# A change to a kernel

A Trainium2 kernel in Tile for eight cores. Each change is traced through the code before it is run; then its result is given, and at the end why.

## The inputs

From the reference program:

~~~python
D_MODEL = 2048
BATCH = 1
SEQ = 1024
DEPTH = 1
CHUNK = 64
Q_BLOCK = 128
N_MIXERS = 4
BRANCH = D_MODEL
EPS = 1e-6
NEG_INF = -1e30
DIFF_V_DIM = 256
DIFF_HEADS = BRANCH // DIFF_V_DIM
DIFF_QK_DIM = DIFF_V_DIM // 2
BAND_HEAD_DIM = 64
BAND_HEADS = BRANCH // BAND_HEAD_DIM
BAND_PAST_CHUNKS = 8
BAND_PAST = BAND_PAST_CHUNKS * CHUNK
BAND_LEN = BAND_PAST + CHUNK
REL_CLIP = 256
FOX_HEAD_DIM = 128
FOX_HEADS = BRANCH // FOX_HEAD_DIM
POOL_WINDOWS = (2, 4, 8, 16)
POOL_GROUP = BRANCH // len(POOL_WINDOWS)
kernel_name = "hybrid_interleaved_streaming_encoder"
_drawn_inputs = setup_float32
def setup_float32(seed: int = 0) -> dict:
    key = jax.random.key(0)
    ks = jax.random.split(key, 24)
    f32 = jnp.float32
    def nrm(k, shape, scale):
        return jax.random.normal(k, shape, f32) * scale
    D, W = D_MODEL, BRANCH
    return {
        "x": nrm(ks[0], (BATCH, SEQ, D), 1.0),
        "c": nrm(ks[1], (BATCH, D), 1.0),
        "ada_w": nrm(ks[2], (DEPTH, D, 3 * D), 0.5 * D ** -0.5),
        "ada_b": nrm(ks[3], (DEPTH, 3 * D), 0.02),
        "norm_pre": 1.0 + nrm(ks[4], (DEPTH, D), 0.05),
        "norm_post": 1.0 + nrm(ks[5], (DEPTH, D), 0.05),
        "diff_w_in": nrm(ks[6], (D, 4 * W), D ** -0.5),
        "diff_w_out": nrm(ks[7], (W, D), W ** -0.5),
        "diff_lambda_q1": nrm(ks[8], (DIFF_QK_DIM,), 0.1),
        "diff_lambda_k1": nrm(ks[9], (DIFF_QK_DIM,), 0.1),
        "diff_lambda_q2": nrm(ks[10], (DIFF_QK_DIM,), 0.1),
        "diff_lambda_k2": nrm(ks[11], (DIFF_QK_DIM,), 0.1),
        "diff_subln": 1.0 + nrm(ks[12], (DIFF_V_DIM,), 0.05),
        "band_w_in": nrm(ks[13], (D, 4 * W), D ** -0.5),
        "band_w_out": nrm(ks[14], (W, D), W ** -0.5),
        "band_rel_bias": nrm(ks[15], (BAND_HEADS, 2 * REL_CLIP + 1), 0.5),
        "fox_w_in": nrm(ks[16], (D, 4 * W + FOX_HEADS), D ** -0.5),
        "fox_w_out": nrm(ks[17], (W, D), W ** -0.5),
        "fox_forget_bias": 2.0 + nrm(ks[18], (FOX_HEADS,), 0.5),
        "pool_w_in": nrm(ks[19], (D, 2 * W), D ** -0.5),
        "pool_w_out": nrm(ks[20], (W, D), W ** -0.5),
        "pool_group_w": nrm(ks[21], (len(POOL_WINDOWS), POOL_GROUP, POOL_GROUP), POOL_GROUP ** -0.5),
        "pool_scale": 1.0 + nrm(ks[22], (W,), 0.1),
    }
def setup_float32(seed=0):
    import zlib
    import numpy as np
    out = dict(_drawn_inputs(seed))
    spreads = {}
    factors = {'norm_pre': 3.249,
     'norm_post': 3.669,
     'diff_lambda_q1': 6.293,
     'diff_lambda_k1': 8.0,
     'diff_lambda_q2': 6.444,
     'diff_lambda_k2': 5.28,
     'diff_subln': 4.149}
    for name, (base, spread) in spreads.items():
        noise = np.random.default_rng([zlib.crc32(name.encode()), seed]).standard_normal(out[name].shape)
        drawn = base * np.exp(spread * noise) if base else spread * noise
        out[name] = __import__('jax').numpy.asarray(drawn.astype(out[name].dtype))
    for name, factor in factors.items():
        out[name] = (out[name] * factor).astype(out[name].dtype)
    return out
def setup_inputs():
    return {k: jnp.asarray(v).astype(jnp.bfloat16) for k, v in setup_float32(0).items()}
~~~

## The kernel

This version passes the check below. Lines that stand in the diff are not repeated here, as marked.

~~~python
from contextlib import ExitStack
import concourse.bass as bass
from concourse import mybir
from concourse.libnrt import PhysicalAddress, get_dma_mask_from_physical, logical_to_physical_core_id
ALL = [list(range(8))]
ACT = mybir.ActivationFunctionType
ALU = mybir.AluOpType
AX = mybir.AxisListType
BF = mybir.dt.bfloat16
F32 = mybir.dt.float32
D = 2048
S = 1024
KT = 16
EPS = 1e-6
LAMBDA_INIT = 0.8 - 0.6
QK_SCALE = 128 ** -0.5
def input_shard_spec():
    eight = ("core_a", "core_b", "hbm")
    return {"c": (None, eight), "ada_w": (None, eight, None)}
def kernel(tc, ins, outs):
    nc = tc.nc
    out = outs[0]
    x = ins["x"][0]
    ada_w = ins["ada_w"][0]
    ada_b = ins["ada_b"]
    w_in = ins["diff_w_in"]
    w_out = ins["diff_w_out"]
    with ExitStack() as ctx:
        const = ctx.enter_context(tc.sbuf_pool(name="const", bufs=1))
        big = ctx.enter_context(tc.sbuf_pool(name="big", bufs=1))
        wk = ctx.enter_context(tc.sbuf_pool(name="wk", bufs=2))
        st = ctx.enter_context(tc.sbuf_pool(name="st", bufs=4))
        early_ctx = ExitStack()
        early = early_ctx.enter_context(tc.sbuf_pool(name="early", bufs=1))
        ps_acc = ctx.enter_context(tc.psum_pool(name="ps_acc", bufs=2))
        ps_s = ctx.enter_context(tc.psum_pool(name="ps_s", bufs=2))
        ps_o = ctx.enter_context(tc.psum_pool(name="ps_o", bufs=2))
        def acc(shape, dt, name):
            return ps_acc.tile(shape, dt, name=name, tag="acc")
        def spb(shape, dt, name):
# ... lines 41 to 47 stand in the diff
            out=ident[:], in_=ident[:], pattern=[[-1, 128]], compare_op=ALU.not_equal,
            fill=1.0, base=0, channel_multiplier=1)
        half = const.tile([128, 1], F32, name="half")
# ... lines 51 to 66 stand in the diff
        AC = 512
        for n in range(0, 2 * D, AC):
            nc.sync.dma_start(out=ada[:, :, n:n + AC], in_=aw[:, :, n:n + AC])
# ... lines 70 to 80 stand in the diff
        nc.scalar.activation(th[:], csp[:], ACT.Tanh, scale=0.5)
# ... lines 82 to 108 stand in the diff
        selg = const.tile([68, 4, 1], F32, name="selg")
        nc.vector.tensor_reduce(selg[:, :, 0], ident[0:68, 0:68].rearrange("p (m g) -> p g m", g=4), axis=AX.X,
# ... lines 111 to 245 stand in the diff
        ls = const.tile([1, 2], F32, name="ls")
        nc.vector.reduce_sum(ls[:], lprod[:], axis=AX.X)
        le = const.tile([1, 2], F32, name="le")
        nc.scalar.activation(le[:], ls[:], ACT.Exp)
        lam1 = const.tile([1, 1], F32, name="lam1")
        nc.vector.tensor_tensor(lam1[:], le[:, 1:2], le[:, 0:1], ALU.subtract)
        nc.vector.tensor_scalar(lam1[:], lam1[:], -LAMBDA_INIT, None, ALU.add)
        lamp = ob([128, 1], F32, "lamp")
        nc.tensor.matmul(lamp[:], lhsT=onesf[:], rhs=lam1[:], start=True, stop=True)
        neglam = const.tile([128, 1], F32, name="neglam")
# ... lines 256 to 263 stand in the diff
            nc.tensor.matmul(gpp[g * 32:(g + 1) * 32, :], lhsT=ones[:, 0:32],
                             rhs=rows[:, 768 + g * 512:768 + (g + 1) * 512],
# ... lines 266 to 290 stand in the diff
            evac_z(t, p[:, 256:512])
        def proj_qk(b):
            for m in (0, 2, 1, 3):
                p = acc([128, 512], F32, "pqk")
                g, mm = divmod(m, 2)
                for k in range(KT):
                    nc.tensor.matmul(p[:], lhsT=w_sb[:, k, g, mm * 128:(mm + 1) * 128],
                                     rhs=hT[:, b * 32:(b + 1) * 32, :, k],
                                     start=(k == 0), stop=(k == KT - 1))
                nc.scalar.activation(qkT[:, m, b * 512:(b + 1) * 512], p[:], ACT.Copy,
                                     scale=QK_SCALE if g == 0 else 1.0)
        def scores(i):
            nk = (i + 1) * 128
            sums = st.tile([128, 2], F32, name="sums")
            mx = st.tile([128, 2], F32, name="mx")
            P = []
            for m in range(2):
                sp = spb([128, 1024], F32, "sp")
                for c in range(0, nk, 512):
                    w = min(512, nk - c)
                    last = c + w == nk
                    nc.tensor.matmul(sp[:, c:c + w], lhsT=qkT[:, m, i * 128:(i + 1) * 128],
                                     rhs=qkT[:, 2 + m, c:c + w], start=True, stop=not last)
                    if last:
                        nc.tensor.matmul(sp[:, nk - 64:nk], lhsT=mq[:], rhs=mk[:], start=False, stop=True)
                nc.vector.tensor_reduce(mx[:, m:m + 1], sp[:, 0:nk], axis=AX.X, op=ALU.max, negate=True)
                pm = wk.tile([128, S], BF, name=f"pm{m}")
                nc.scalar.activation(pm[:, 0:nk], sp[:, 0:nk], ACT.Exp, bias=mx[:, m:m + 1],
                                     accum_out=sums[:, m:m + 1])
                P.append(pm)
            return P, sums
        def attend(i, cc, P, sums):
            nk = (i + 1) * 128
            tot = st.tile([128, 2], F32, name="tot")
            nc.vector.reciprocal(tot[:], sums[:])
            nl = st.tile([128, 1], F32, name="nl")
            nc.vector.tensor_tensor(nl[:], tot[:, 1:2], neglam[:], ALU.mult)
            nc.vector.tensor_scalar(P[1][:, 0:nk], P[1][:, 0:nk], nl[:], None, ALU.mult)
            at = P[0]
            nc.vector.scalar_tensor_tensor(at[:, 0:nk], P[0][:, 0:nk], tot[:, 0:1], P[1][:, 0:nk],
                                           ALU.mult, ALU.add)
            atp = ob([128, S], BF, "atp")
            for kb in range(i + 1):
                nc.tensor.transpose(atp[:, kb * 128:(kb + 1) * 128], at[:, kb * 128:(kb + 1) * 128], ident[:])
            aT = wk.tile([128, S], BF, name="aT")
            nc.scalar.copy(aT[:, 0:nk], atp[:, 0:nk])
            op = ob([128, 256], F32, "op")
            for kb in range(i + 1):
                nc.tensor.matmul(op[:], lhsT=aT[:, kb * 128:(kb + 1) * 128], rhs=v_sb[:, kb, :],
                                 start=(kb == 0), stop=(kb == i))
            oss = st.tile([128, 1], F32, name="oss")
            junk2 = wk.tile([128, 256], BF, name="junk2", tag="jk")
            nc.scalar.activation(junk2[:], op[:], ACT.Square, scale=1.0 / 16, accum_out=oss[:])
            nc.vector.tensor_scalar(oss[:], oss[:], EPS, None, ALU.add)
            ors = st.tile([128, 1], F32, name="ors")
            nc.gpsimd.tensor_tensor(ors[:], oss[:], half[:], ALU.pow)
            og = wk.tile([128, 256], BF, name="og", bufs=4)
            nc.vector.scalar_tensor_tensor(og[:], op[:], ors[:], zg[:, i, :], ALU.mult, ALU.mult)
            b, t = divmod(i, 2)
            n = cc.remote_dma_broadcast_einops(orecv[b][t * 16:(t + 1) * 16, :, :], og[:], remote_sem=sem_o[b],
                                               rearrange="R (S j) c -> S j R c")
            if t == 1:
                cc.wait_inc(sem_o[b], 2 * n, acquire=[orecv[b][:]])
        G = const.tile([128, 512], BF, name="G")
        def gate():
            gp = acc([128, 512], F32, "gp")
            for k in range(2):
                for q in range(4):
                    nc.tensor.matmul(gp[q * 32:(q + 1) * 32, :], lhsT=cact[:, k:k + 1].to_broadcast([128, 32]),
                                     rhs=adag[:, k, q * 512:(q + 1) * 512],
                                     start=(k == 0), stop=(k == 1), tile_position=(0, q * 32))
            grow = wk.tile([128, 512], BF, name="grow", tag="jk")
            nc.vector.tensor_copy(grow[:], gp[:])
            glow = wk.tile([128, 512], BF, name="glow", tag="jk")
            nc.vector.tensor_tensor(glow[:], gp[:], grow[:], ALU.subtract)
            for i, (src, sem) in enumerate(((grow, sem_gate), (glow, sem_gate2))):
                n = cc.remote_dma_broadcast_einops(gall[i * 32:(i + 1) * 32, :], src[::32, :], remote_sem=sem,
                                                   repeat="R p c -> S (R p) c")
                cc.wait_inc(sem, n, acquire=[gall[i * 32:(i + 1) * 32, :]])
        def gate2():
            gb = acc([128, 512], F32, "gb")
            nc.tensor.matmul(gb[:], lhsT=sel[:].rearrange("q g i -> q (g i)"), rhs=gall[:], start=True, stop=True)
            nc.vector.tensor_tensor(G[:], gb[:], gpost[:], ALU.mult)
        def out_body(b):
            orows = orecv[b][:].rearrange("p r c -> p (r c)")
            if b % 2 == 0:
                op = acc([128, KT, 32], BF, "orp")
                yp = acc([128, 512], F32, "yp")
            else:
                both = spb([128, 1024], F32, "both")
                yp = both[:, 0:512]
                op = both[:, 512:768].bitcast(BF).rearrange("p (k j) -> p k j", j=32)
            for k in range(KT):
                nc.tensor.transpose(op[:, k, :], orows[:, k * 128:(k + 1) * 128], ident[0:32, 0:32])
            oT = wk.tile([128, KT, 32], BF, name="oT")
            nc.vector.tensor_copy(oT[:], op[:])
            for k in range(KT):
                for g in range(4):
                    nc.tensor.matmul(yp[g * 32:(g + 1) * 32, :], lhsT=oT[:, k, :],
                                     rhs=wo[k // 4][:, k % 4, g * 512:(g + 1) * 512],
                                     start=(k == 0), stop=(k == KT - 1), tile_position=(0, g * 32))
            return yp
        def out_norm(b, yp):
            junk3 = wk.tile([128, 512], BF, name="junk3", tag="jk")
            yss = st.tile([128, 1], F32, name="yss")
            nc.scalar.activation(junk3[:], yp, ACT.Square, scale=D ** -0.5, accum_out=yss[:])
            yg = wk.tile([128, 512], F32, name="yg")
            nc.vector.tensor_tensor(yg[:], yp, G[:], ALU.mult)
            ssp = ob([128, 1], F32, "ssp")
            nc.tensor.matmul(ssp[:], lhsT=quad[:].rearrange("p g i -> p (g i)"), rhs=yss[:], start=True, stop=True)
            yv = st.tile([128, 1], F32, name="yv")
            nc.vector.tensor_scalar(yv[:], ssp[:], EPS, None, ALU.add)
            yrs = st.tile([128, 1], F32, name="yrs")
            nc.gpsimd.tensor_tensor(yrs[:], yv[:], half[:], ALU.pow)
            fin = every[:, b, 0, :]
            nc.vector.scalar_tensor_tensor(fin, yg[:], yrs[:], xres[:, b, :], ALU.mult, ALU.add)
        def to_rank0(bs):
            for arm in tc.SwitchCoreId([mybir.EngineType.Pool, mybir.EngineType.SP], n=512):
                rank = arm.logical % 8
                if rank == 0:
                    for b in bs:
                        cc.wait_inc(sem_f[b], arrivals, acquire=[every[:, b]])
                        write_out(b)
                else:
                    node = arm.node_id_4
                    dst = logical_to_physical_core_id(arm.logical - rank, node)
                    pa = PhysicalAddress.from_phys(dst, node_id=node)
                    mask = get_dma_mask_from_physical(arm.pa.phys, dst)
                    for b in bs:
                        cc.remote_dma(every[:, b, rank, :], every[:, b, 0, :], remote_sem=sem_f[b],
                                      pid=pa.pnc, routing_id=pa.rid, dma_engine_mask=mask)
        def write_out(b):
            for g in range(4):
                for t in range(2):
                    r0 = b * 256 + t * 128
                    p0 = g * 32 + t * 16
                    nc.sync.dma_start(
                        out=out[0, r0:r0 + 128, g * 512:(g + 1) * 512].rearrange("(r j) c -> j r c", j=16),
                        in_=every[p0:p0 + 16, b, :, :])
# ... lines 430 to 438 stand in the diff
        late = ctx.enter_context(tc.sbuf_pool(name="late", bufs=1, reuse_waits="tile"))
        wov = w_out.rearrange("(kt p) n -> p kt n", p=128)
        wo = []
        for k in range(0, KT, 4):
            wot = late.tile([128, 4, D], BF, name=f"wo{k}")
            nc.sync.dma_start(out=wot[:], in_=wov[:, k:k + 4, :])
            wo.append(wot)
        for i in range(4):
            attend(i, cc, *scores(i))
        proj_qk(1)
        gate2()
        proj_vz(4)
        s4 = scores(4)
        proj_vz(5)
        attend(4, cc, *s4)
        s5 = scores(5)
        proj_vz(6)
        attend(5, cc, *s5)
        s6 = scores(6)
        proj_vz(7)
        cc1.close()
        every = big.tile([128, 4, 8, 512], BF, name="every", tag="w_sb")
        with tc.collective(replica_groups=ALL, shared_outs=[orecv[3][:], every[:]], sems=5) as cc:
            sem_o.append(cc.sems[0])
            sem_f = cc.sems[1:5]
            attend(6, cc, *s6)
            attend(7, cc, *scores(7))
            y0 = out_body(0)
            out_norm(0, y0)
            y1 = out_body(1)
            out_norm(1, y1)
            y2 = out_body(2)
            to_rank0((0, 1))
            out_norm(2, y2)
            y3 = out_body(3)
            to_rank0((2,))
            out_norm(3, y3)
            to_rank0((3,))
~~~

## The check

Each version is built for the chip and then run in the instruction-level simulator with its race detector on. The run must end, and the outputs must be finite and agree with the reference within bounds. A version can fail by a data race, a semaphore race, a deadlock, NaN or inf, wrong values, a read of memory that it has not written, or a refusal by the build. The simulator fills memory that was never written with NaN and refuses most reads of bytes that still belong to an earlier tile. Tile gives a tile its slot at its first write; tiles of one tag take their slots in the order in which the code first writes them, while other ready work may be reordered; a deadlock over slots is found when the kernel is built.

## Change 1, to the kernel above

~~~diff
--- before.py
+++ after.py
@@ -41,7 +41,44 @@
             return ps_s.tile(shape, dt, name=name, tag="sp")
         def ob(shape, dt, name):
             return ps_o.tile(shape, dt, name=name, tag="o")
-        rows_act = nc.scalar.snap(nc.scalar.partition_id() * 16)
+        qkT = big.tile([128, 4, S], BF, name="qkT")
+        v_sb = big.tile([128, 8, 256], BF, name="v_sb")
+        zg = big.tile([128, 8, 256], BF, name="zg")
+        gs = const.tile([128, 256], BF, name="gs")
+        hT = big.tile([128, 64, 16, KT], BF, name="hT")
+        orecv = [big.tile([32, 8, 256], BF, name=f"orecv{b}") for b in range(4)]
+        xr = early.tile([128, 2, 8, KT, 16], BF, name="xr")
+        hA = early.tile([128, KT, 256], BF, name="hA")
+        mall = const.tile([128, 9, 32], F32, name="mall")
+        gall = const.tile([68, 512], BF, name="gall")
+        w_sb = big.tile([128, KT, 4, 256], BF, name="w_sb", tag="w_sb")
+        ww = w_in.rearrange("(kt p) n -> p kt n", p=128)
+        aw = ada_w.rearrange("(kt p) n -> p kt n", p=128)
+        xres = big.tile([128, 4, 512], BF, name="xres")
+        rows = early.tile([1, 512 + 256 + D], BF, name="rows")
+        adag = early.tile([128, 2, D], BF, name="adag")
+        def h_tile(t, k):
+            return hA[:, k, t * 128:(t + 1) * 128] if t < 2 else hT[:, t * 8:(t + 1) * 8, :, k]
+        def evac_v(t, p):
+            nc.vector.tensor_copy(v_sb[:, t, :], p)
+        def evac_z(t, p):
+            tz = wk.tile([128, 256], F32, name="tz")
+            nc.scalar.activation(tz[:], p, ACT.Tanh, scale=0.5)
+            sz = wk.tile([128, 256], BF, name="sz", bufs=4)
+            nc.vector.scalar_tensor_tensor(sz[:], tz[:], 1.0, p, ALU.add, ALU.mult)
+            nc.gpsimd.tensor_tensor(zg[:, t, :], sz[:], gs[:], ALU.mult)
+        def proj(t, ga, gb):
+            p = acc([128, (gb - ga) * 256], F32, "pvz")
+            for k in range(KT):
+                nc.tensor.matmul(p[:], lhsT=h_tile(t, k), rhs=w_sb[:, k, ga:gb, :],
+                                 start=(k == 0), stop=(k == KT - 1))
+            return p
+        def load_w(g, k0, k1):
+            nc.sync.dma_start(out=w_sb[:, k0:k1, g, :], in_=ww[:, k0:k1, bass.ds(c0 + g * D, 256)])
+        def after(dst, src):
+            nc.vector.tensor_copy(dst, src)
+        start = ExitStack()
+        start.enter_context(tc.manual_schedule())
         ident = const.tile([128, 128], BF, name="ident")
         nc.gpsimd.memset(ident[:], 0.0)
         nc.gpsimd.affine_select(
@@ -51,16 +88,14 @@
         nc.vector.memset(half[:], -0.5)
         ones = const.tile([1, 128], BF, name="ones")
         nc.vector.memset(ones[:], 1.0)
-        wz = const.tile([128, 512], BF, name="wz")
-        nc.vector.memset(wz[:], 0.0)
+        onesf = const.tile([1, 128], F32, name="onesf")
+        nc.vector.memset(onesf[:], 1.0)
         cs = const.tile([2, 128], BF, name="cs")
         cg = const.tile([48, 128], BF, name="cg")
         ada = early.tile([128, 2, 2 * D], BF, name="ada")
-        aw = ada_w.rearrange("(kt p) n -> p kt n", p=128)
-        w_sb = big.tile([128, KT, 4, 256], BF, name="w_sb", tag="w_sb")
-        ww = w_in.rearrange("(kt p) n -> p kt n", p=128)
         xown = early.tile([128, D], BF, name="xown")
         nc.sync.dma_start(out=cs[:], in_=ins["c"][0].rearrange("(a b) -> a b", b=128))
+        rows_act = nc.scalar.snap(nc.scalar.partition_id() * 16)
         nc.scalar.dma_start(out=xown[:], in_=x.rearrange("(t r) c -> t r c", t=8)[:, bass.ds(rows_act, 16), :])
         nc.scalar.dma_start(out=cg[0:16, :], in_=ins["norm_pre"][0].rearrange("(a b) -> a b", b=128))
         nc.scalar.dma_start(out=cg[16:48, :], in_=ada_b[0, 0:2 * D].rearrange("(a b) -> a b", b=128))
@@ -70,11 +105,15 @@
         pid = nc.sync.partition_id()
         c0 = nc.sync.snap(pid * 256)
         r16 = nc.sync.snap(pid * 16)
-        def load_w(g, k0, k1, fence):
-            if fence is not None:
-                nc.vector.tensor_copy(w_sb[0:1, k0, g, 0:1], fence)
-            nc.sync.dma_start(out=w_sb[:, k0:k1, g, :], in_=ww[:, k0:k1, bass.ds(c0 + g * D, 256)])
-        load_w(2, 0, 4, None)
+        load_w(2, 0, 4)
+        cc1 = ExitStack()
+        cc = cc1.enter_context(tc.collective(
+            replica_groups=ALL,
+            shared_outs=[xr[:], hT[:], mall[:, 0:8, :], gall[0:64, :]] + [o[:] for o in orecv[0:3]], sems=12))
+        sem_mod, sem_gate, sem_gate2, sem_h01, sem_h47 = cc.sems[0:5]
+        sem_h = cc.sems[5:7]
+        sem_x = cc.sems[7:9]
+        sem_o = list(cc.sems[9:12])
         csp = ob([128, 2], BF, "csp")
         nc.tensor.transpose(csp[:], cs[:], ident[0:2, 0:2])
         th = const.tile([128, 2], F32, name="th")
@@ -82,27 +121,151 @@
         cact = const.tile([128, 2], BF, name="cact")
         nc.vector.tensor_scalar(th[:], th[:], 0.5, 0.5, ALU.mult, ALU.add)
         nc.vector.tensor_tensor(cact[:], th[:], csp[:], ALU.mult)
-        invd = const.tile([128, 1], F32, name="invd")
-        nc.vector.tensor_scalar(invd[:], cact[:, 0:1], 0.0, 1.0 / D, ALU.mult, ALU.add)
-        rootd = const.tile([128, 1], F32, name="rootd")
-        nc.vector.tensor_scalar(rootd[:], cact[:, 0:1], 0.0, D ** -0.5, ALU.mult, ALU.add)
-        warm = acc([128, 512], F32, "warm")
-        def spin(n, dep):
-            for _ in range(n):
-                nc.tensor.matmul(warm[:], lhsT=dep, rhs=wz[:], start=True, stop=True)
-        hT = big.tile([128, 64, 16, KT], BF, name="hT")
-        orecv = [big.tile([32, 8, 256], BF, name=f"orecv{b}") for b in range(4)]
-        xr = early.tile([128, 2, 8, KT, 16], BF, name="xr")
-        mall = const.tile([128, 9, 32], F32, name="mall")
-        gall = const.tile([68, 512], BF, name="gall")
-        cc1 = ExitStack()
-        cc = cc1.enter_context(tc.collective(
-            replica_groups=ALL,
-            shared_outs=[xr[:], hT[:], mall[:, 0:8, :], gall[0:64, :]] + [o[:] for o in orecv[0:3]], sems=11))
-        sem_mod, sem_gate, sem_h47 = cc.sems[0:3]
-        sem_h23, sem_h01, sem_gate2 = cc.sems[3:6]
-        sem_x = cc.sems[6:8]
-        sem_o = list(cc.sems[8:11])
+        mq = const.tile([128, 128], BF, name="mq")
+        nc.gpsimd.memset(mq[:], 0.0)
+        nc.gpsimd.memset(mq[:, 0:64], 1.0)
+        mk = const.tile([128, 64], BF, name="mk")
+        nc.gpsimd.memset(mk[:], -1e30 / 128)
+        mp = acc([128, 32], F32, "mp")
+        def mod_cols(n0, n1):
+            for n in range(n0, n1):
+                for k in range(2):
+                    nc.tensor.matmul(mp[:, n:n + 1], lhsT=ada[:, k, n * 128:(n + 1) * 128], rhs=cact[:, k:k + 1],
+                                     start=(k == 0), stop=(k == 1))
+        mod_cols(0, 20)
+        ss = st.tile([128, 1], F32, name="ss")
+        sq = st.tile([128, 2], F32, name="sq")
+        xh = xown[:].rearrange("p (a b) -> p a b", a=2)
+        xn = early.tile([128, 2, 1024], BF, name="xn")
+        xl = early.tile([128, 2, 1024], BF, name="xl")
+        nc.scalar.activation(xl[:, 0, :], xh[:, 0, :], ACT.Square, scale=D ** -0.5, accum_out=sq[:, 0:1])
+        nc.vector.scalar_tensor_tensor(xl[:, 1, :], xh[:, 1, :], 1.0 / D, xh[:, 1, :], ALU.mult, ALU.mult,
+                                       accum_out=sq[:, 1:2])
+        nc.vector.scalar_tensor_tensor(ss[:], sq[:, 0:1], EPS, sq[:, 1:2], ALU.add, ALU.add)
+        rs = st.tile([128, 1], F32, name="rs")
+        nc.gpsimd.tensor_tensor(rs[:], ss[:], half[:], ALU.pow)
+        for q in range(2):
+            nc.vector.tensor_scalar(xn[:, q, :], xh[:, q, :], rs[:], None, ALU.mult)
+        tx = ob([128, KT, 32], BF, "tx")
+        for k in range(KT):
+            nc.tensor.transpose(tx[:, k, :], xn[0:32, k // 8, (k % 8) * 128:(k % 8) * 128 + 128], ident[0:32, 0:32])
+        mod_cols(20, 24)
+        xs = early.tile([128, 2, KT, 16], BF, name="xs")
+        def send_x(t):
+            m = cc.remote_dma_broadcast_einops(
+                xr[:, t].rearrange("p r k j -> p r (k j)"), xs[:, t].rearrange("p k j -> p (k j)"),
+                remote_sem=sem_x[t], repeat="R p c -> S p R c")
+            cc.wait_inc(sem_x[t], m, acquire=[xr[:, t]])
+        nc.vector.tensor_copy(xs[:, 0, 0:8, :], tx[:, 0:8, 0:16])
+        nc.scalar.copy(xs[:, 0, 8:16, :], tx[:, 8:16, 0:16])
+        send_x(0)
+        xp = [spb([128, 8, 128], F32, "tp") for q in range(2)]
+        cgp = ob([128, 48], BF, "cgp")
+        nc.tensor.transpose(cgp[:], cg[:], ident[0:48, 0:48])
+        npre = const.tile([128, KT], F32, name="npre")
+        nc.vector.tensor_copy(npre[:], cgp[:, 0:16])
+        nc.vector.tensor_copy(mall[:, 8, 0:16], cgp[:, 16:32])
+        nc.vector.tensor_scalar(mall[:, 8, 16:32], cgp[:, 32:48], 1.0, None, ALU.add)
+        mod_cols(24, 28)
+        mod_cols(28, 32)
+        mpart = const.tile([128, 32], F32, name="mpart")
+        def low(q):
+            nc.vector.scalar_tensor_tensor(xl[:, q, :], xh[:, q, :], rs[:], xn[:, q, :], ALU.mult, ALU.subtract)
+        def full(q):
+            for kk in range(8):
+                for i, part in enumerate((xn, xl)):
+                    nc.tensor.matmul(xp[q][:, kk, :], lhsT=part[:, q, kk * 128:(kk + 1) * 128], rhs=ident[:],
+                                     start=(i == 0), stop=(i == 1))
+        nc.vector.tensor_copy(mpart[:], mp[:])
+        n = cc.remote_dma_broadcast_einops(mall[:, 0:8, :], mpart[:], remote_sem=sem_mod, repeat="R p c -> S p R c")
+        cc.wait_inc(sem_mod, n, acquire=[mall[:, 0:8, :]])
+        after(w_sb[0:1, 4:16:4, 2, 0:1], mpart[0:1, 0:3])
+        for k in range(4, KT, 4):
+            load_w(2, k, k + 4)
+        low(0)
+        low(1)
+        full(0)
+        full(1)
+        mod = const.tile([128, 32], F32, name="mod")
+        nc.vector.tensor_reduce(mod[:], mall[:].rearrange("p r m -> p m r"), axis=AX.X, op=ALU.add)
+        bcol = mod[:, 0:16]
+        acol = const.tile([128, KT], F32, name="acol")
+        nc.vector.tensor_tensor(acol[:], mod[:, 16:32], npre[:], ALU.mult)
+        def modulate(t):
+            for k in range(KT):
+                dst = hA[:, k, t * 128:(t + 1) * 128].rearrange("p (r j) -> p r j", j=16)
+                if k % 3 == 2:
+                    nc.scalar.activation(dst, xr[:, t, :, k, :], ACT.Identity,
+                                         scale=acol[:, k:k + 1], bias=bcol[:, k:k + 1])
+                else:
+                    nc.vector.tensor_scalar(dst, xr[:, t, :, k, :], acol[:, k:k + 1], bcol[:, k:k + 1],
+                                            ALU.mult, ALU.add)
+        def send_h(ta, tb, ho, sem):
+            m = cc.remote_dma_broadcast_einops(
+                hT[:, ta * 8:tb * 8].rearrange("p (t r) j k -> p t r (j k)", r=8),
+                ho[:].rearrange("p t j k -> p t (j k)"),
+                remote_sem=sem, repeat="R p t c -> S p t R c")
+            cc.wait_inc(sem, m, acquire=[hT[:, ta * 8:tb * 8]])
+        def cols(c, n):
+            return c.unsqueeze(1).to_broadcast([128, n, c.shape[1]])
+        def own_h(ta, tb, name):
+            n = (tb - ta) * 16
+            ho = early.tile([128, tb - ta, 16, KT], BF, name=name)
+            hm = early.tile([128, 32, KT], F32, name=name + "m", tag="hm")
+            for q in range(2):
+                nc.vector.tensor_tensor(
+                    hm[:, 0:n, q * 8:(q + 1) * 8],
+                    xp[q][:, :, ta * 16:tb * 16].rearrange("p k j -> p j k"),
+                    cols(acol[:, q * 8:(q + 1) * 8], n), ALU.mult)
+            nc.vector.tensor_tensor(ho[:].rearrange("p t j k -> p (t j) k"), hm[:, 0:n], cols(bcol, n), ALU.add)
+            return ho
+        h47 = early.tile([128, 4, 16, KT], BF, name="h47")
+        def own_h47(k0, k1):
+            for k in range(k0, k1):
+                src = xp[k // 8][:, k % 8, 64:128].rearrange("p (t j) -> p t j", j=16)
+                nc.scalar.activation(h47[:, :, :, k], src, ACT.Identity, scale=acol[:, k:k + 1], bias=bcol[:, k:k + 1])
+        modulate(0)
+        nc.vector.tensor_copy(xs[:, 1, 0:8, :], tx[:, 0:8, 16:32])
+        nc.scalar.copy(xs[:, 1, 8:16, :], tx[:, 8:16, 16:32])
+        send_x(1)
+        v0 = proj(0, 2, 3)
+        h2 = own_h(2, 3, "h2")
+        send_h(2, 3, h2, sem_h[0])
+        h3 = own_h(3, 4, "h3")
+        send_h(3, 4, h3, sem_h[1])
+        after(w_sb[0:1, 0:16:8, 3, 0:1], h3[0:1, 0, 0, 0:2])
+        load_w(3, 0, 8)
+        load_w(3, 8, KT)
+        after(w_sb[0:1, 0, 1, 0:1], h3[0:1, 0, 0, 0:1])
+        load_w(1, 0, KT)
+        own_h47(0, 4)
+        modulate(1)
+        evac_v(0, v0[:])
+        v1 = proj(1, 2, 3)
+        h01 = own_h(0, 2, "h01")
+        send_h(0, 2, h01, sem_h01)
+        after(w_sb[0:1, 0, 0, 0:1], h01[0:1, 0, 0, 0:1])
+        load_w(0, 0, KT)
+        own_h47(4, KT)
+        send_h(4, 8, h47, sem_h47)
+        evac_v(1, v1[:])
+        evac_v(2, proj(2, 2, 3)[:])
+        evac_v(3, proj(3, 2, 3)[:])
+        for i, nme in enumerate(("q1", "k1", "q2", "k2")):
+            nc.sync.dma_start(out=rows[:, i * 128:(i + 1) * 128], in_=ins["diff_lambda_" + nme][:].unsqueeze(0))
+        nc.sync.dma_start(out=rows[:, 512:768], in_=ins["diff_subln"][:].unsqueeze(0))
+        nc.sync.dma_start(out=rows[:, 768:], in_=ins["norm_post"][:, :])
+        nc.sync.dma_start(out=adag[:], in_=aw[:, :, 2 * D:])
+        nc.sync.dma_start(out=gall[64:68, :], in_=ada_b[0, 2 * D:].rearrange("(a b) -> a b", b=512))
+        for g in range(4):
+            for t in range(2):
+                p0 = g * 32 + t * 16
+                nc.sync.dma_start(
+                    out=xres[p0:p0 + 16, :, :],
+                    in_=x.rearrange("(b t r) c -> t r b c", b=4, t=2)[t, bass.ds(r16, 16), :, g * 512:(g + 1) * 512])
+        for t in range(4):
+            evac_z(t, proj(t, 3, 4)[:])
+        start.close()
         quad = const.tile([128, 4, 32], F32, name="quad")
         nc.vector.tensor_reduce(quad[:, 0, :], ident[:].rearrange("p (b i) -> p i b", i=32), axis=AX.X, op=ALU.add)
         nc.vector.tensor_copy(quad[:, 1:4, :], quad[:, 0:1, :].to_broadcast([128, 3, 32]))
@@ -111,135 +274,6 @@
                                 op=ALU.add)
         sel = const.tile([68, 4, 32], BF, name="sel")
         nc.vector.tensor_copy(sel[:], selg[:].to_broadcast([68, 4, 32]))
-        mq = const.tile([128, 128], BF, name="mq")
-        nc.gpsimd.memset(mq[:], 0.0)
-        nc.gpsimd.memset(mq[:, 0:64], 1.0)
-        mk = const.tile([128, 64], BF, name="mk")
-        nc.gpsimd.memset(mk[:], -1e30 / 128)
-        ss = st.tile([128, 1], F32, name="ss")
-        sq = st.tile([128, 2], F32, name="sq")
-        xh = xown[:].rearrange("p (a b) -> p a b", a=2)
-        xn = early.tile([128, 2, 1024], BF, name="xn")
-        xl = early.tile([128, 2, 1024], BF, name="xl")
-        nc.scalar.activation(xl[:, 0, :], xh[:, 0, :], ACT.Square, scale=rootd[:], accum_out=sq[:, 0:1])
-        nc.vector.scalar_tensor_tensor(xl[:, 1, :], xh[:, 1, :], invd[:], xh[:, 1, :], ALU.mult, ALU.mult,
-                                       accum_out=sq[:, 1:2])
-        nc.vector.scalar_tensor_tensor(ss[:], sq[:, 0:1], EPS, sq[:, 1:2], ALU.add, ALU.add)
-        rs = st.tile([128, 1], F32, name="rs")
-        nc.gpsimd.tensor_tensor(rs[:], ss[:], half[:], ALU.pow)
-        mp = acc([128, 32], F32, "mp")
-        for n in range(32):
-            for k in range(2):
-                nc.tensor.matmul(mp[:, n:n + 1], lhsT=ada[:, k, n * 128:(n + 1) * 128], rhs=cact[:, k:k + 1],
-                                 start=(k == 0), stop=(k == 1))
-        mpart = const.tile([128, 32], F32, name="mpart")
-        nc.vector.tensor_copy(mpart[0:1, 0:1], rs[0:1, :])
-        nc.vector.tensor_copy(mpart[:], mp[:])
-        n = cc.remote_dma_broadcast_einops(mall[:, 0:8, :], mpart[:], remote_sem=sem_mod, repeat="R p c -> S p R c")
-        cc.wait_inc(sem_mod, n, acquire=[mall[:, 0:8, :]])
-        load_w(2, 4, KT, mpart[0:1, 0:1])
-        for q in range(2):
-            nc.vector.tensor_scalar(xn[:, q, :], xh[:, q, :], rs[:], None, ALU.mult)
-        tx = ob([128, KT, 32], BF, "tx")
-        for k in range(KT):
-            nc.tensor.transpose(tx[:, k, :], xn[0:32, k // 8, (k % 8) * 128:(k % 8) * 128 + 128], ident[0:32, 0:32])
-        xs = early.tile([128, 2, KT, 16], BF, name="xs")
-        def send_x(t):
-            if t > 0:
-                nc.vector.tensor_copy(xs[0:1, t, 0, 0:1], mpart[0:1, 0:1])
-            for q in range(2):
-                eng = nc.vector.tensor_copy if q == 0 else nc.scalar.copy
-                eng(xs[:, t, q * 8:(q + 1) * 8, :], tx[:, q * 8:(q + 1) * 8, t * 16:(t + 1) * 16])
-            m = cc.remote_dma_broadcast_einops(
-                xr[:, t].rearrange("p r k j -> p r (k j)"), xs[:, t].rearrange("p k j -> p (k j)"),
-                remote_sem=sem_x[t], repeat="R p c -> S p R c")
-            cc.wait_inc(sem_x[t], m, acquire=[xr[:, t]])
-        send_x(0)
-        send_x(1)
-        xp = []
-        for q in range(2):
-            nc.vector.scalar_tensor_tensor(xl[:, q, :], xh[:, q, :], rs[:], xn[:, q, :], ALU.mult, ALU.subtract)
-            tp = spb([128, 8, 128], F32, "tp")
-            for kk in range(8):
-                for i, part in enumerate((xn, xl)):
-                    nc.tensor.matmul(tp[:, kk, :], lhsT=part[:, q, kk * 128:(kk + 1) * 128], rhs=ident[:],
-                                     start=(i == 0), stop=(i == 1))
-            xp.append(tp)
-        cgp = ob([128, 48], BF, "cgp")
-        nc.tensor.transpose(cgp[:], cg[:], ident[0:48, 0:48])
-        npre = const.tile([128, KT], F32, name="npre")
-        nc.vector.tensor_copy(npre[:], cgp[:, 0:16])
-        nc.vector.tensor_copy(mall[:, 8, 0:16], cgp[:, 16:32])
-        nc.vector.tensor_scalar(mall[:, 8, 16:32], cgp[:, 32:48], 1.0, None, ALU.add)
-        mod = const.tile([128, 32], F32, name="mod")
-        nc.vector.tensor_reduce(mod[:], mall[:].rearrange("p r m -> p m r"), axis=AX.X, op=ALU.add)
-        bcol = mod[:, 0:16]
-        acol = const.tile([128, KT], F32, name="acol")
-        nc.vector.tensor_tensor(acol[:], mod[:, 16:32], npre[:], ALU.mult)
-        hA = early.tile([128, KT, 256], BF, name="hA")
-        def modulate(t):
-            for k in range(KT):
-                dst = hA[:, k, t * 128:(t + 1) * 128].rearrange("p (r j) -> p r j", j=16)
-                if k % 2 == 0:
-                    nc.vector.tensor_scalar(dst, xr[:, t, :, k, :], acol[:, k:k + 1], bcol[:, k:k + 1],
-                                            ALU.mult, ALU.add)
-                else:
-                    nc.scalar.activation(dst, xr[:, t, :, k, :], ACT.Identity,
-                                         scale=acol[:, k:k + 1], bias=bcol[:, k:k + 1])
-        def send_h(ta, tb, ho, sem):
-            tot = 0
-            for t in range(ta, tb):
-                tot += cc.remote_dma_broadcast_einops(
-                    hT[:, t * 8:(t + 1) * 8].rearrange("p r j k -> p r (j k)"),
-                    ho[:, t - ta].rearrange("p j k -> p (j k)"),
-                    remote_sem=sem, repeat="R p c -> S p R c")
-            cc.wait_inc(sem, tot, acquire=[hT[:, ta * 8:tb * 8]])
-        def cols(c, n):
-            return c.unsqueeze(1).to_broadcast([128, n, c.shape[1]])
-        def own_h(ta, tb, name):
-            n = (tb - ta) * 16
-            ho = early.tile([128, tb - ta, 16, KT], BF, name=name)
-            hm = early.tile([128, n, KT], F32, name=name + "m", tag="hm")
-            for q in range(2):
-                nc.vector.tensor_tensor(
-                    hm[:, :, q * 8:(q + 1) * 8],
-                    xp[q][:, :, ta * 16:tb * 16].rearrange("p k j -> p j k"),
-                    cols(acol[:, q * 8:(q + 1) * 8], n), ALU.mult)
-            nc.vector.tensor_tensor(ho[:].rearrange("p t j k -> p (t j) k"), hm[:], cols(bcol, n), ALU.add)
-            return ho
-        modulate(0)
-        modulate(1)
-        h23 = own_h(2, 4, "h23")
-        send_h(2, 4, h23, sem_h23)
-        load_w(3, 0, KT, h23[0:1, 0, 0, 0:1])
-        load_w(1, 0, KT, h23[0:1, 0, 0, 0:1])
-        load_w(0, 0, KT, h23[0:1, 0, 0, 0:1])
-        h01 = own_h(0, 2, "h01")
-        h47 = early.tile([128, 4, 16, KT], BF, name="h47")
-        for k in range(KT):
-            src = xp[k // 8][:, k % 8, 64:128].rearrange("p (t j) -> p t j", j=16)
-            nc.scalar.activation(h47[:, :, :, k], src, ACT.Identity, scale=acol[:, k:k + 1], bias=bcol[:, k:k + 1])
-        send_h(0, 2, h01, sem_h01)
-        send_h(4, 8, h47, sem_h47)
-        rows = early.tile([1, 512 + 256 + D], BF, name="rows")
-        nc.vector.tensor_copy(rows[:, 0:896:128], h23[0:1, 0, 0, 0:7])
-        for i, nme in enumerate(("q1", "k1", "q2", "k2")):
-            nc.sync.dma_start(out=rows[:, i * 128:(i + 1) * 128], in_=ins["diff_lambda_" + nme][:].unsqueeze(0))
-        nc.sync.dma_start(out=rows[:, 512:768], in_=ins["diff_subln"][:].unsqueeze(0))
-        nc.sync.dma_start(out=rows[:, 768:], in_=ins["norm_post"][:, :])
-        adag = early.tile([128, 2, D], BF, name="adag")
-        nc.vector.tensor_copy(adag[0:1, 0, 0:1], h01[0:1, 0, 0, 0:1])
-        nc.sync.dma_start(out=adag[:], in_=aw[:, :, 2 * D:])
-        nc.sync.dma_start(out=gall[64:68, :], in_=ada_b[0, 2 * D:].rearrange("(a b) -> a b", b=512))
-        xres = big.tile([128, 4, 512], BF, name="xres")
-        for g in range(4):
-            for t in range(2):
-                p0 = g * 32 + t * 16
-                nc.sync.dma_start(
-                    out=xres[p0:p0 + 16, :, :],
-                    in_=x.rearrange("(b t r) c -> t r b c", b=4, t=2)[t, bass.ds(r16, 16), :, g * 512:(g + 1) * 512])
-        onesf = const.tile([1, 128], F32, name="onesf")
-        nc.vector.memset(onesf[:], 1.0)
         lprod = early.tile([1, 2, 128], F32, name="lprod")
         lqk4 = rows[:, 0:512].rearrange("p (a b c) -> p a b c", a=2, b=2)
         nc.vector.tensor_tensor(lprod[:], lqk4[:, :, 0, :], lqk4[:, :, 1, :], ALU.mult)
@@ -256,8 +290,6 @@
         nc.vector.tensor_copy(neglam[:], lamp[:])
         gsp = ob([128, 256], F32, "gsp")
         nc.tensor.matmul(gsp[:], lhsT=ones[:], rhs=rows[:, 512:768], start=True, stop=True)
-        gs = const.tile([128, 256], BF, name="gs")
-        nc.gpsimd.tensor_copy(gs[0:1, 0:1], hT[0:1, 31, 0, 0:1])
         nc.scalar.activation(gs[:], gsp[:], ACT.Copy, scale=0.5 * (1.0 - LAMBDA_INIT))
         gpp = ob([128, 512], F32, "gpp")
         for g in range(4):
@@ -266,25 +298,6 @@
                              start=True, stop=True, tile_position=(0, g * 32))
         gpost = const.tile([128, 512], BF, name="gpost")
         nc.scalar.copy(gpost[:], gpp[:])
-        qkT = big.tile([128, 4, S], BF, name="qkT")
-        v_sb = big.tile([128, 8, 256], BF, name="v_sb")
-        zg = big.tile([128, 8, 256], BF, name="zg")
-        def evac_v(t, p):
-            nc.vector.tensor_copy(v_sb[:, t, :], p)
-        def evac_z(t, p):
-            tz = wk.tile([128, 256], F32, name="tz")
-            nc.scalar.activation(tz[:], p, ACT.Tanh, scale=0.5)
-            sz = wk.tile([128, 256], BF, name="sz")
-            nc.vector.scalar_tensor_tensor(sz[:], tz[:], 1.0, p, ALU.add, ALU.mult)
-            nc.gpsimd.tensor_tensor(zg[:, t, :], sz[:], gs[:], ALU.mult)
-        def h_tile(t, k):
-            return hA[:, k, t * 128:(t + 1) * 128] if t < 2 else hT[:, t * 8:(t + 1) * 8, :, k]
-        def proj(t, ga, gb):
-            p = acc([128, (gb - ga) * 256], F32, "pvz")
-            for k in range(KT):
-                nc.tensor.matmul(p[:], lhsT=h_tile(t, k), rhs=w_sb[:, k, ga:gb, :],
-                                 start=(k == 0), stop=(k == KT - 1))
-            return p
         def proj_vz(t):
             p = proj(t, 2, 4)
             evac_v(t, p[:, 0:256])
@@ -430,9 +443,6 @@
         arrivals = sum(
             bin(get_dma_mask_from_physical(logical_to_physical_core_id(r, 0), logical_to_physical_core_id(0, 0))).count("1")
             for r in range(1, 8))
-        for g, ev in ((2, evac_v), (3, evac_z)):
-            for t in range(4):
-                ev(t, proj(t, g, g + 1)[:])
         proj_qk(0)
         gate()
         early_ctx.close()
~~~

### Trace

1. The diff by hunk.
   - Hunk 1: tiles move to the top, among them `qkT`, `v_sb`, `zg`, `gs`, `hT`, `orecv`, `xr`, `hA`, `w_sb`, `rows` and `adag`. So do `evac_v`, `evac_z` (`sz` now has bufs=4), `proj` and `load_w` without its fence. `after` is new, and `tc.manual_schedule()` is entered on `start`.
   - Hunk 2: `wz` goes, `onesf` comes earlier, and `rows_act` moves down.
   - Hunk 3: `load_w(2, 0, 4)`; the collective gets sems=12.
   - Hunk 4: `invd`, `rootd`, `warm` and `spin` go. `mod_cols`, the x statistics, `send_x`, `full`, `modulate`, `own_h`, the weight loads, four V projections, the `rows`/`adag`/`xres` DMAs and four Z projections come in, then `start.close()`.
   - Hunks 5 and 6: the old copies of that work are removed.
   - Hunk 7: the `gs` allocation and its one-element fence are removed; the activation that fills `gs` stays.
   - Hunks 8 and 9: the old definitions and the old V/Z loop are removed.

2. Semaphores. `cc.sems[0:5]` gives five names, `[5:7]` is `sem_h`, `[7:9]` is `sem_x` and `[9:12]` is `sem_o`: 5+2+2+3 = 12, equal to sems=12. `send_h(2, 3, h2, sem_h[0])` and `send_h(3, 4, h3, sem_h[1])` use one semaphore each, and `sem_h01` and `sem_h47` serve one send each. Each wait takes the count that its own broadcast returned. No semaphore is shared by two sends here.

3. Broadcast shapes. For `send_h(4, 8, ...)`, `hT[:, 32:64]` becomes [128, 4, 8, 256] and the source is [128, 4, 256]; the pattern "R p t c -> S p t R c" matches. For (2,3), `hT[:, 16:24]` becomes [128, 1, 8, 256]. Both agree.

4. PSUM slots. The "acc" tag has two slots, taken in this order: `mp`, `v0`, `v1`, then the later `pvz` tiles. `v1` needs the slot of `mp`, whose last reader is `nc.vector.tensor_copy(mpart[:], mp[:])`, well before. The third projection needs the slot of `v0`, read by `evac_v(0, v0[:])` before `v1` is traced. The "o" tag goes `csp`, `tx`, `cgp`, then `lamp`. `cgp` takes the slot of `csp`, last read for `cact`. `lamp` follows the second copy out of `tx`. Does any of these wait on a later instruction? None does.

5. Accumulation bits. In `mod_cols`, column n does start at k=0 and finishes at k=1 before column n+1. A start clears the bits of the whole bank on the quadrants the matmul writes, not the data, as the Trainium skill's PSUM page states, so finished columns keep their values. The pieces (0,20), (20,24), (24,28), (28,32) cover 32 columns, with transposes into other banks between them. `full(q)` closes each 128-column group before the next one. These sums stand.

6. Weight loads. Group 2 is loaded as 0–4, then 4–8, 8–12 and 12–16. Group 3 is loaded as 0–8 and 8–16; groups 1 and 0 are loaded whole. The `after` copies write one element at k=4,8,12 or k=0,8 and are overwritten by the loads that follow. Destination `w_sb[0:1, 4:16:4, 2, 0:1]` has shape [1,3,1] against `mpart[0:1, 0:3]` of [1,3]. Three elements stand against three; whether the builder objects to the rank is not shown. `mpart` is written just before.

7. The removed operands. `invd[:]` becomes the constant `1.0 / D`, and `rootd[:]` becomes `scale=D ** -0.5`. Immediate scalars are legal on both engines. `own_h` reads PSUM `xp` on the Vector engine with a single PSUM input, since `cols(acol...)` is in SBUF. `low(0)` overwrites `xl[:, 0, :]`, which held only the junk of Square. No fault.

8. Moved names and their writers. `hA` is written by `modulate(0)` and `modulate(1)` before `proj(0, ...)` and `proj(1, ...)`. `hT[:, 16:24]` is acquired by the wait in `send_h(2, 3, ...)` before `proj(2, ...)`, and likewise block 3. `v_sb` and `zg` are written by their evacuations. That leaves `gs`.

9. Who writes `gs` before its first read? The allocation `gs = const.tile([128, 256], BF, name="gs")` is at the top and writes nothing. The only printed writer left is `nc.scalar.activation(gs[:], gsp[:], ACT.Copy, scale=0.5 * (1.0 - LAMBDA_INIT))`, after `start.close()` and after the `quad`, `sel` and `lamp` work. The former second writer, `nc.gpsimd.tensor_copy(gs[0:1, 0:1], hT[0:1, 31, 0, 0:1])`, is deleted.

10. The readers. Inside the manual block stands `for t in range(4): evac_z(t, proj(t, 3, 4)[:])`. At t=0, `evac_z` computes `tz` and `sz`, then issues `nc.gpsimd.tensor_tensor(zg[:, 0, :], sz[:], gs[:], ALU.mult)`. At t=1, t=2 and t=3 the same read recurs. All four are traced before the writer. In the old code the loop `for g, ev in ((2, evac_v), (3, evac_z))` stood after the activation on `gs`, near `proj_qk(0)`.

11. Could the dependency tracker still put the write first? Dependencies come from the access history in traced order, so a read with no earlier write gets no read-after-write edge. The later activation gets a write-after-read edge on those four products, which orders it after them. Does `bufs=4` on `sz` hold the products back until `gs` exists? It only lets four `sz` tiles live together; it adds no edge from the activation. The block boundary does not help either, because the write lies past `start.close()`.

12. What the read meets. `gs` has had no first write, so by the stated rule it has no slot yet, and its 128 × 512 bytes hold nothing written. The four products ask for unwritten memory on every schedule. Blocks 4 to 7 use `proj_vz` after the activation and would be right, but blocks 0 to 3 come first.

13. Forecast. Semaphore counts, PSUM slots, accumulation groups and the other moved tiles close. The rank of the `after` copies is a possible build objection that no line settles. The read of `gs` in `evac_z` ahead of its only writer is certain from traced order. The expected first failure is a read of memory that was never written; NaN in `zg` would be the consequence if the read were let through.

Verdict before the run: it reads memory that it has not written, or goes out of bounds (chance of passing: 5 in 100).

### Result

The version read memory that it had not written, or went out of bounds.

~~~text
concourse.bass_interp.WorkerFailure: Worker process crashed during simulation: 1 (exit code 1), 2 (exit code 1), 3 (exit code 1), 4 (exit code 1), 5 (exit code 1), 6 (exit code 1), 7 (exit code 1), 8 (exit code 1)
Worker 1 raised RuntimeError: Attempt to read data for sbuf tensor gs_121 (id: 9) accessed memory that's uninitialized
(The other workers' errors are in this exception's `raised`, and on stderr.)
~~~

## Trying a fix

Steps 9 to 12 found this fault: the message's gs_121 is the `gs` tile read by `evac_z`, and all eight workers crash. The repair puts its writer, with `gsp`, ahead of the Z loop, after the `rows` loads; the loop then stays inside the manual block.

~~~diff
--- before.py
+++ after.py
@@ -264,4 +264,7 @@
                     out=xres[p0:p0 + 16, :, :],
                     in_=x.rearrange("(b t r) c -> t r b c", b=4, t=2)[t, bass.ds(r16, 16), :, g * 512:(g + 1) * 512])
+        gsp = ob([128, 256], F32, "gsp")
+        nc.tensor.matmul(gsp[:], lhsT=ones[:], rhs=rows[:, 512:768], start=True, stop=True)
+        nc.scalar.activation(gs[:], gsp[:], ACT.Copy, scale=0.5 * (1.0 - LAMBDA_INIT))
         for t in range(4):
             evac_z(t, proj(t, 3, 4)[:])
@@ -289,7 +292,4 @@
         neglam = const.tile([128, 1], F32, name="neglam")
         nc.vector.tensor_copy(neglam[:], lamp[:])
-        gsp = ob([128, 256], F32, "gsp")
-        nc.tensor.matmul(gsp[:], lhsT=ones[:], rhs=rows[:, 512:768], start=True, stop=True)
-        nc.scalar.activation(gs[:], gsp[:], ACT.Copy, scale=0.5 * (1.0 - LAMBDA_INIT))
         gpp = ob([128, 512], F32, "gpp")
         for g in range(4):
~~~

The activation now precedes all four products in the Z loop and the later ones, so each gets a read-after-write edge. The "o" order becomes `csp`, `tx`, `cgp`, `gsp`, `lamp`, `gpp`; `gsp` takes the slot of `cgp`, whose last reads precede `send_x(1)`. No bytes are added and `rows` is loaded before. The remaining risk is a race that the early crash hid, which weighs modestly. Chance of passing: 86 in 100.

The patched version passed the check.

The pass confirms that filling `gs` ahead of the Z loop ends the unwritten read and that no second fault lay behind it in the simulator; the patched version was not run on a chip. It cures the fault and keeps the loop inside the manual block. In the order of the code the first Z projection now stands behind the `gsp` matmul, which needs the `rows` load. Moving the Z loop past the old activation would also mend the order, but outside that block.

## Why change 1 failed

A read traced before any write has nothing to wait for, and the later write is ordered after it; this follows from the code's order and the stated check on unwritten memory. Before the change the loop over `(2, evac_v), (3, evac_z)` stood after the activation. A chip would be harmed too: by the code, those four gates would be multiplied by whatever bytes `gs` held (not run).

The trace in hindsight. The forecast was right. Steps 9 and 10 decided it, and step 11 rightly found that neither `bufs=4` nor the block boundary supplies the missing order.

Step 1 numbers nine hunks where the diff has eight: hunk 5 alone removes the old copies of the work, hunk 6 removes the `gs` allocation and its fence, hunk 7 the old definitions and hunk 8 the V/Z loop. Step 2 is wrong for `sem_o`: in `attend` two broadcasts, at t = 0 and t = 1, share `sem_o[b]`, and the one wait takes `2 * n`; the change leaves those lines alone, and they played no part in the failure. Step 5 puts transposes between all the pieces of `mod_cols`; none stands between (24, 28) and (28, 32), which changes nothing in its conclusion.

Recounted and holding: 5+2+2+3 = 12 semaphores, 32 columns in `mod_cols`, 128 × 512 bytes for `gs`.

The open doubt in step 6, the [1,3,1] destination against [1,3], is settled as far as the build and the simulator go: the patched version keeps that line and passed. The trace named no second fault, and the run showed none.

To carry over. When a block of work is moved ahead of its setup, check for each tile that the block reads, also inside helper functions, as `gs` inside `evac_z`, that what fills it still comes before the first read; an allocation moved to the top writes nothing.
